# A change to a kernel

A Trainium2 kernel in raw Bass. Each change is traced through the code before it is run; then its result is given, and at the end why.

## The inputs

From the reference program:

~~~python
D_MODEL = 1024
BATCH = 1
SEQ = 256
DEPTH = 1
D_MIX = D_MODEL
EPS = 1e-6
NEG = -1e30
FORCE = 1e6
F_FLOOR = 1e-30
NSA_HEADS = 8
NSA_KV_GROUPS = 2
NSA_HD = 64
CMP_LEN = 32
CMP_STRIDE = 16
CMP_HID = 256
SEL_BLOCK = 64
SEL_TOPK = 16
SEL_QBLOCK = 32
WINDOW = 512
WIN_QBLOCK = 128
HG_HEADS = 4
HG_DK = 128
HG_DV = 128
HG_CHUNK = 64
D_FF = 2752
NSA_WIDTH = NSA_HEADS * NSA_HD
HG_WIDTH = HG_HEADS * HG_DV
KV_W = NSA_KV_GROUPS * NSA_HD
IN_SIZES = (NSA_WIDTH, KV_W, KV_W, KV_W, KV_W, KV_W, KV_W, NSA_HEADS * 3,
            HG_HEADS * HG_DK, HG_HEADS * HG_DK, HG_WIDTH, HG_WIDTH)
IN_COLS = sum(IN_SIZES)
IN_SPLITS = tuple(int(v) for v in np.cumsum(IN_SIZES)[:-1])
DEPTH_2 = 2
N_A = DEPTH_2 // 2
N_B = DEPTH_2 - N_A
PLE_DIM = 256
FOX_HEADS = 16
FOX_HEAD_DIM = D_MODEL // FOX_HEADS
FOX_IN = 3 * D_MODEL + FOX_HEADS
FOX_GATE_BIAS = 3.0
MLA_HEADS = 16
QK_NOPE_DIM = 128
QK_ROPE_DIM = 64
V_HEAD_DIM = 128
Q_LORA_RANK = 384
KV_LORA_RANK = 256
ROPE_THETA = 10000.0
def setup_inputs(seed=0):
    out = dict(first_inputs(seed))
    for name, value in second_inputs(seed + 1).items():
        if name != "x":
            out[name + "_2"] = value
    return out
def setup_inputs(seed=0):
    import zlib
    import numpy as np
    out = dict(_drawn_inputs(seed))
    spreads = {}
    factors = {'ffn1_norm': 5.764,
     'mix_norm': 4.595,
     'cmp_pos_k': 8.0,
     'cmp_pos_v': 22.148,
     'hgrn_out_norm': 7.341,
     'ffn2_norm': 8.0,
     'final_norm': 2.926,
     'ple_b_gate_2': 8.0,
     'fox_b_f_2': 44.448,
     'mla_q_norm_2': 8.0,
     'kv_norm_2': 8.0}
    for name, (base, spread) in spreads.items():
        noise = np.random.default_rng([zlib.crc32(name.encode()), seed]).standard_normal(out[name].shape)
        drawn = base * np.exp(spread * noise) if base else spread * noise
        out[name] = __import__('jax').numpy.asarray(drawn.astype(out[name].dtype))
    for name, factor in factors.items():
        out[name] = (out[name] * factor).astype(out[name].dtype)
    return out
~~~

## The kernel

This version passes the check below. Parts that the changes do not touch are left out, as marked.

~~~python
from contextlib import ExitStack
import numpy as np
import concourse.bass as bass
from concourse import mybir
F32 = mybir.dt.float32
F32R = mybir.dt.float32r
ALU = mybir.AluOpType
ACTF = mybir.ActivationFunctionType
AX_X = mybir.AxisListType.X
P = 128
SEQ = 256
TB = SEQ // P
D = 1024
KD = D // P
RMS_EPS = 1e-6
LN_EPS = 1e-5
ALPHA = (2 * 2) ** 0.25
MASKED = -1e30
FF_TILES = 22
GU = KD * 2 * P
# ... lines 21 to 36 left out
FOX_H = 16
# ... lines 38 to 41 left out
CHUNK = 3072
RAW_SLOTS = 4
# ... lines 44 to 79 left out
        self.engine = engine
        self.seen = {}
    def wait_ge(self, sem, value):
        if value > self.seen.get(id(sem), 0):
            self.engine.wait_ge(sem, value)
            self.seen[id(sem)] = value
# ... lines 86 to 94 left out
class Chunk:
    def __init__(self, name, source, cols, cuts, by_pool, at):
        self.name, self.source, self.cols, self.at = name, source, cols, at
        self.pieces = list(zip(cuts, cuts[1:]))
        self.by_pool = by_pool
        self.packed = False
        self.slot = self.landed = self.pair = self.before = None
        self.hi_at = self.lo_at = self.pool_at = None
def weight_stream(t):
    def cuts(name, i, cols):
        part = lambda n: tuple(cols * j // n for j in range(n + 1))
# ... lines 106 to 112 stand in the diff
            return (0, GU // 2, GU, cols)
        if name in ("ple0_g1", "ple1_g1") and i == 0:
            return (0, GU // 2, GU, cols)
        if (name == "fox_qk" and i >= 2) or (name == "fox_o1" and i == 0):
            return part(4)
        if (name == "mla_up" and i >= 2) or (name == "mla_o1" and i == 0):
            return part(6)
        return (0, cols // 4 * 2, cols)
# ... lines 121 to 127 stand in the diff
    behind_cmp = {("hg_fq", 2): 0, ("hg_fq", 3): 1, ("hg_v", 0): 2, ("hg_v", 1): 3}
    for name in ("ffn_a", "nsa_a", "nsa_v", "hg_g", "hg_fq", "hg_v", "nsa_b", "nsa_c", "w_out1", "w_out2",
                 "ffn_b", "ffn_c", "fox_f", "fox_v", "fox_qk", "fox_o1", "fox_o2", "ffn_d", "ple0_p",
                 "ple0_g1", "ple0_g2", "ffn_e", "kv_down1", "kv_down2", "mla_dq", "mla_up", "mla_o1", "mla_o2",
                 "ffn_f", "ple1_p", "ple1_g1", "ple1_g2"):
        for i in range(t[name].shape[0]):
# ... lines 134 to 136 left out
            chunks[-1].packed = name in ("ffn_a", "ffn_b") and i == FF_TILES - 1
    landed = [0] * RAW_SLOTS
    split = []
    for i, c in enumerate(chunks):
        c.slot = i % RAW_SLOTS
        landed[c.slot] += 16
        c.landed = landed[c.slot]
        if not c.pieces:
            continue
        c.pair = len(split) % 2
        c.before = split[-2] if len(split) >= 2 else None
        split.append(i)
    order = [(i, j) for i in split for j in range(len(chunks[i].pieces))]
    for name in FFN:
        at = first[name]
        down = (at, len(chunks[at].pieces) - 1)
# ... lines 153 to 157 left out
    hi = lo = pool = 0
    for i, c in enumerate(chunks):
        c.hi_at, c.lo_at, c.pool_at = ([0] * len(c.pieces) for _ in range(3))
    for i, j in order:
        c = chunks[i]
        hi += 1
        if j < c.by_pool:
# ... lines 165 to 168 left out
    return chunks, first, place
HELD = (2, 2, 2, 4, 4, 4)
# ... lines 171 to 179 stand in the diff
def build(nc, t, out):
    with ExitStack() as ctx:
        def sb(name, shape, dt=F32, on=ctx):
            return on.enter_context(nc.sbuf_tensor(name, shape, dt))
        def sem(name):
            return ctx.enter_context(nc.semaphore(name))
        pe, act, dve, pool, sp = (Line(e) for e in (nc.tensor, nc.scalar, nc.vector, nc.gpsimd, nc.sync))
        chunks, first, place = weight_stream(t)
        w_landed = [sem(f"w_landed_{i}") for i in range(RAW_SLOTS)]
# ... lines 189 to 191 left out
        out_gain_landed, cmp_landed, kvq_landed, ple_landed, out_landed = (
            sem(n) for n in ("out_gain_landed", "cmp_landed", "kvq_landed", "ple_landed", "out_landed"))
# ... lines 194 to 196 left out
        acc_made, added, squared, rooted, normed, turned, xT_hi_made, xT_lo_made, x_scaled = (
            sem(n) for n in ("acc_made", "added", "squared", "rooted", "normed", "turned", "xT_hi_made", "xT_lo_made",
                             "x_scaled"))
        minus_half_made, mean_made = sem("minus_half_made"), sem("mean_made")
        gate_up_made, gate_summed, silu_made, h_made, h_hi_made, h_lo_made, down_made = (
            sem(n) for n in ("gate_up_made", "gate_summed", "silu_made", "h_made", "h_hi_made", "h_lo_made", "down_made"))
        act_own, dve_own = Own(act, sem("act_own")), Own(dve, sem("dve_own"))
        raw = [sb(f"w_raw{i}", [P, CHUNK]) for i in range(RAW_SLOTS)]
        w_hi = [sb(f"w_hi{i}", [P, CHUNK], F32R) for i in range(2)]
        w_lo = [sb(f"w_lo{i}", [P, CHUNK], F32R) for i in range(2)]
        x = sb("x", [P, TB, D])
        xn = sb("xn", [P, TB, D])
        with ExitStack() as lent:
            lent_x = sb("lent_x", [P, 2 * KD * SEQ], on=lent)
        xT = sb("xT", [P, KD, 2, SEQ], F32R)
        xT_hi, xT_lo = xT[:, :, 0, :], xT[:, :, 1, :]
        gains = sb("gains", [P, 2 * D])
        const = sb("const", [P, N_CONST])
        sig = [sb(f"ff_silu{i}", [P, SEQ]) for i in range(2)]
        up_sum = sb("ff_up", [P, SEQ])
        with ExitStack() as lent:
            lent_h = sb("lent_h", [P, 4 * SEQ], on=lent)
        hT_hi = [sb(f"hT_hi{i}", [P, SEQ], F32R) for i in range(2)]
        hT_lo = [sb(f"hT_lo{i}", [P, SEQ], F32R) for i in range(2)]
        with ExitStack() as held:
            sb("held_below", [P, HELD_AT // 4], on=held)
            held_hi, held_lo = (sb(f"held_w_{n}", [P, 2, D], F32R, held) for n in ("hi", "lo"))
            sb("held_between", [P, 776], on=held)
            hT_hi += [sb(f"held_hT_hi{i}", [P, SEQ], F32R, held) for i in range(2)]
            hT_lo += [sb(f"held_hT_lo{i}", [P, SEQ], F32R, held) for i in range(2)]
        row_sums = sb("row_sums", [P, TB, 2])
        square_sums = sb("square_sums", [P, TB, 2])
        minus_mean = sb("minus_mean", [P, TB])
        rstd = sb("rstd", [P, TB])
        expo = sb("minus_half", [P, 1])
        small = sb("small", [P, 64])
# ... lines 233 to 243 left out
        def downs_signalled(f):
            return sum(FF_TILES - n for n in HELD[:f])
        def freed(i, upto):
            c = chunks[i]
            at = c.at
            if c.name in FFN:
                f = FFN.index(c.name)
                if upto <= GU:
                    return gate_up_made, FF_TILES * f + at + 1
                if at < FF_TILES - HELD[f]:
                    return down_made, downs_signalled(f) + at + 1
                return acc_made, 4 * FFN_NORM[f]
            return {
# ... lines 257 to 260 left out
                "fox_o1": (out_used, 3 + at), "fox_o2": (acc_made, 20),
                "ple0_p": (proj_made, 4), "ple0_g1": (out_used, 5 + at), "ple0_g2": (acc_made, 28),
                "kv_down1": (mla_tile, 2), "kv_down2": (mla_tile, 4), "mla_dq": (mla_tile, 6),
                "mla_up": (mla_tile, 14 + 8 * at), "mla_o1": (out_used, 7 + at), "mla_o2": (acc_made, 36),
                "ple1_p": (proj_made, 8), "ple1_g1": (out_used, 12 + at), "ple1_g2": (acc_made, 44),
            }[c.name]
# ... lines 267 to 273 stand in the diff
                units = raw[c.slot][:, a:b].rearrange("p (g u) -> p g u", u=P)[:, :, 0:64]
                return units, [w[c.pair][:, a // 2:b // 2].rearrange("p (g u) -> p g u", u=64) for w in (w_hi, w_lo)]
# ... lines 276 to 282 stand in the diff
            a, b = c.pieces[piece]
            act.wait_ge(w_landed[c.slot], c.landed)
            if is_held(c, piece):
                f = FFN.index(c.name)
# ... lines 287 to 292 stand in the diff
                act.wait_ge(*freed(c.before, b))
            src, (hi, _) = split_views(c, piece)
            nc.scalar.activation(hi, src, ACTF.Copy).then_inc(w_hi_made, 1)
        def split_lo(i, piece):
            c = chunks[i]
            dve.wait_ge(w_hi_made, c.hi_at[piece])
            src, (hi, lo) = split_views(c, piece)
            nc.vector.tensor_tensor(lo, src, hi.bitcast(F32), ALU.subtract).then_inc(w_lo_made, 1)
        def split_lo_pool(i):
            c = chunks[i]
            for piece in range(c.by_pool):
                a, b = c.pieces[piece]
                pool.wait_ge(w_hi_made, c.hi_at[piece])
                nc.gpsimd.tensor_tensor(w_lo[c.pair][:, a:b], raw[c.slot][:, a:b], w_hi[c.pair][:, a:b].bitcast(F32),
                                        ALU.subtract).then_inc(w_lo_pool_made, 1)
        def wait_split(line, i, a=0, b=CHUNK):
            c = chunks[i]
            for j, (p, q) in enumerate(c.pieces):
                if p < b and q > a:
                    if j < c.by_pool:
# ... lines 313 to 324 left out
        def feature_major_twice(o, hi, lo, col):
            for k in range(KD):
# ... lines 327 to 329 left out
                ins = nc.tensor.matmul(o, hi[:, c], xT[:, k, :, :], start=(k == 0), stop=(k == KD - 1))
# ... lines 331 to 351 left out
        def pe_turn(n, src, pieces=range(4)):
            for p in pieces:
                b, half = piece_of(n, p)
                k0, bank = 4 * half, psum[4 + 2 * b + half]
                if n not in BY_BLOCKS:
                    pe_warm(({9: 20}.get(n, 13 if n >= 4 else 10), 3, 2, 0)[p])
                pe.wait_ge(normed, 4 * n + p + 1)
                for i in range(4):
                    ins = nc.tensor.transpose(bank[:, i * P:(i + 1) * P], src[:, b, (k0 + i) * P:(k0 + i + 1) * P], ident)
                ins.then_inc(turned, 1)
        def pe_first(n, src, i, tiles):
# ... lines 363 to 371 left out
            def of_low(ks, signal=None):
                for j, o in enumerate(tiles):
                    for k in ks:
                        c = slice((len(tiles) * k + j) * P, (len(tiles) * k + j + 1) * P)
                        ins = nc.tensor.matmul(o, hi[:, c], xT_lo[:, k, :], start=False, stop=(k == KD - 1))
# ... lines 377 to 379 left out
            def products(signal=None):
                pe_turn(n, src, (0, 1, 2))
                pe.wait_ge(xT_hi_made, 4 * n + front_pieces(n))
                of_high(front)
                pe_turn(n, src, (3,))
# ... lines 385 to 391 left out
        def by_two_sums(f, i):
            return i < FF_TILES - 1 and (i > 0 or FFN_INPUT[f] in BY_FIRST_BLOCK)
        def summed_tiles(f, i):
            return sum(by_two_sums(g, j) for g in range(f + 1) for j in range(FF_TILES) if g < f or j <= i)
        def ff_banks(f, i):
            by_block = FFN_INPUT[f] in BY_FIRST_BLOCK
# ... lines 398 to 400 left out
            width = SEQ if i == FF_TILES - 1 else 2 * SEQ
            return psum[at][:, 0:width], psum[at + 1][:, 0:width]
        def hT_of(f, i):
            return i % 2 if i < FF_TILES - 2 or HELD[f] == 2 else 2 + i % 2
        def block_tokens(n, i, width, o, b, a_hi, a_lo):
            hi, lo = w_hi[chunks[i].pair], w_lo[chunks[i].pair]
            wait_split(pe, i)
            for k in range(KD):
# ... lines 409 to 412 left out
            for k in range(KD):
                pe.wait_ge(xT_lo_made, 4 * n + 2 * b + 1 + k // 4)
                ins = nc.tensor.matmul(o, a_lo[:, k, tok_of(b)], hi[:, width * k:width * (k + 1)], start=False, stop=(k == KD - 1))
            return ins
# ... lines 417 to 423 stand in the diff
                    for k in range(KD):
                        pe.wait_ge(xT_lo_made, 4 * n + 2 * b + 1 + k // 4)
# ... lines 426 to 428 left out
                        ins = nc.tensor.matmul(both, hi[:, w], xT[:, k, :, tok_of(b)], start=(k == 0), stop=(k == KD - 1))
# ... lines 430 to 432 left out
            def gate_up(i):
                c = at + i
# ... lines 435 to 440 stand in the diff
                    return
                if i == 0:
                    pe_first(n, src, c, (gate, up))().then_inc(gate_up_made, 1)
                    return
                wait_split(pe, c, 0, GU)
                if i >= 3:
                    pe.wait_ge(h_made, FF_TILES * f + i - 1)
                if i < FF_TILES - 1:
                    feature_major_twice(gate, hi, lo, lambda k: 2 * P * k)
                    feature_major_twice(up, hi, lo, lambda k: 2 * P * k + P).then_inc(gate_up_made, 1)
                    return
                if chunks[c].packed:
                    feature_major(gate, hi, lo, lambda k: P * k, KD, xT_hi, xT_lo, range(KD)).then_inc(gate_up_made, 1)
                    return
                feature_major(gate, hi, lo, lambda k: 2 * P * k, KD, xT_hi, xT_lo, range(KD))
                feature_major(up, hi, lo, lambda k: 2 * P * k + P, KD, xT_hi, xT_lo, range(KD)).then_inc(gate_up_made, 1)
            def down(i, b, halves=(0, 1)):
                c, s = at + i, hT_of(f, i)
                wait_split(pe, c, GU, FF_COLS)
                pe.wait_ge(h_lo_made, FF_TILES * f + i + 1)
                r = slice(0, 64 if chunks[at + i].packed else P)
                if s >= 2:
                    hi, lo = held_hi[r, i % 2, :], held_lo[r, i % 2, :]
                else:
                    hi, lo = (w[chunks[c].pair][r, GU:FF_COLS] for w in (w_hi, w_lo))
                return [token_major(psum[2 * b + half][:, :], hi, lo, lambda j: 512 * half, 512, (0,),
                                    lambda k: hT_hi[s][r, :], lambda k: hT_lo[s][r, :], b, i == 0, i == FF_TILES - 1)
                        for half in halves]
            held = FF_TILES - HELD[f]
            for i in range(FF_TILES):
# ... lines 471 to 474 left out
                elif i > held and HELD[f] > 2:
                    down(i - 1, 0)
            if HELD[f] == 2:
                down(FF_TILES - 2, 1)
                down(FF_TILES - 2, 0)
                for b in range(TB):
                    for ins in down(FF_TILES - 1, b):
# ... lines 482 to 484 left out
            for ins in down(FF_TILES - 1, 0):
                ins.then_inc(acc_made, 1)
            down(held, 1, (1,))
            for i in range(held + 1, FF_TILES - 1):
                down(i, 1)
            for ins in down(FF_TILES - 1, 1):
                ins.then_inc(acc_made, 1)
        def pe_out(names, a_hi, a_lo, k_tiles, per, signal=None, banks=(0, 1, 2, 3), by_blocks=False, begun=False,
                   ahead=lambda c, b, half: None):
            todo = [first[name] + i for name in names for i in range(t[name].shape[0])]
            last = len(todo) - 1
            together = last - 1 if by_blocks else last + 1
            turns = [(c, b) for c in range(together) for b in range(TB)]
            turns += [(c, b) for b in range(TB) for c in range(together, last + 1)]
            for c, b in turns:
                i = todo[c]
                wait_split(pe, i)
                ks = list(range(c * per, min(c * per + per, k_tiles)))
                for half in range(2):
                    ahead(c, b, half)
                    ins = token_major(psum[banks[2 * b + half]][:, :], w_hi[chunks[i].pair], w_lo[chunks[i].pair],
                                      lambda j: D * j + 512 * half, 512, ks, a_hi, a_lo, b,
                                      c == 0 and not begun, c == last)
                    if c == last:
                        ins.then_inc(signal or acc_made, 1)
                if c != last and b == TB - 1:
                    ins.then_inc(out_used, 1)
        def pe_features(i, tiles, signal, a_hi=None, a_lo=None, k_tiles=KD, n=None, col=None):
# ... lines 513 to 518 left out
        def pe_tokens(i, width, tiles, signal):
            wait_split(pe, i)
            for b, (o, free) in enumerate(tiles):
                pe.wait_ge(*free)
                token_major(o, w_hi[chunks[i].pair], w_lo[chunks[i].pair], lambda k: width * k, width, range(KD),
                            lambda k: xT_hi[:, k, :], lambda k: xT_lo[:, k, :], b, True, True).then_inc(signal, 1)
        def act_squares(n, src, mean, blocks=range(TB)):
            for b in blocks:
                for half in range(2):
                    if n == 0:
                        act.wait_ge(x_landed[b], 16)
                    elif mean:
# ... lines 531 to 537 stand in the diff
                    else:
                        aside = xn[:, b, half_of(half)]
                    ins = nc.scalar.activation(aside, src[:, b, half_of(half)], ACTF.Square,
                                               bias=minus_mean[:, b:b + 1] if mean else 0.0,
                                               accum_out=square_sums[:, b, half:half + 1])
                ins.then_inc(squared, 1)
# ... lines 544 to 547 left out
        def act_turn(n, pieces=range(4)):
            for p in pieces:
                hi, _, got = turned_views(n, p)
                act.wait_ge(turned, 4 * n + p + 1)
                nc.scalar.activation(hi, got, ACTF.Copy).then_inc(xT_hi_made, 1)
# ... lines 553 to 555 left out
        def behind_ffn(f):
            nxt = first[FFN[f]] + FF_TILES
            late = {"ffn_a": 1, "ffn_d": 1, "ffn_f": 1}.get(FFN[f], 2)
            return [(nxt, 0), (nxt, 1)], [(nxt + 1, j) for j in range(late)]
        def act_ffn(f, aside=lambda: None, later=lambda: None):
            at, n0 = first[FFN[f]], FF_TILES * f
            def activate(i):
# ... lines 563 to 568 left out
                else:
                    act.wait_ge(gate_up_made, n0 + i + 1)
# ... lines 571 to 576 left out
                elif i >= 2:
# ... lines 578 to 580 left out
            for i in range(FF_TILES - 1):
                if i or FFN[f] != "ffn_c":
# ... lines 583 to 597 left out
        def act_split(i, a=0, b=None):
            for piece in range(a, len(chunks[i].pieces) if b is None else b):
                split_hi(i, piece)
# ... lines 601 to 625 left out
        def dve_ln_apply(n, b, c):
# ... lines 627 to 639 left out
        def dve_turn(n, apply, eps, before_last=lambda: None):
            for p in range(4):
                b, half = piece_of(n, p)
                if p < 2:
                    dve_mean(n, b, eps)
                if p == 3:
                    before_last()
                apply(n, b, half_of(half))
                if p >= 1:
                    dve_low(n, p - 1)
            dve_low(n, 3)
        def dve_norm_blocks(n, add, root=lambda: None, second=lambda: None, between=lambda: None):
            centred = {}
            for b in range(TB):
                add(b)
                dve.wait_ge(gains_landed, 16 * (n + 1))
                dve.wait_ge(mean_made, 2 * (n - 4) + b + 1)
                for half in range(2):
                    c = half_of(half)
                    centred[half] = dve_own.step(nc.vector.scalar_tensor_tensor(
                        xn[:, b, c], x[:, b, c], minus_mean[:, b:b + 1], gains[:, c], ALU.add, ALU.mult))
                dve_mean(n, b, LN_EPS)
                (root, second)[b]()
                dve.wait_ge(rooted, 2 * n + b + 1)
                for half in range(2):
                    c = half_of(half)
                    dve_own.wait(centred[half])
                    nc.vector.scalar_tensor_tensor(x[:, b, c], xn[:, b, c], rstd[:, b:b + 1], gains[:, D + c.start:D + c.stop],
                                                   ALU.mult, ALU.add).then_inc(normed, 1)
                if b == 0:
                    between()
        def dve_lows(n, b):
            dve_low(n, 2 * b)
            dve_low(n, 2 * b + 1)
        def dve_ffn(f, aside=lambda: None, later=lambda: None):
            at, n0 = first[FFN[f]], FF_TILES * f
            def activate(i):
                s, z = i % 2, hT_of(f, i)
                gate, up = ff_banks(f, i)
                if by_two_sums(f, i):
                    dve.wait_ge(gate_up_made, n0 + i + 1)
# ... lines 681 to 709 left out
        def dve_split(i, a=0, b=None):
            for piece in range(a, len(chunks[i].pieces) if b is None else b):
                split_lo(i, piece)
# ... lines 713 to 788 left out
        def pe_mixer():
# ... lines 790 to 795 left out
            def compressed(n):
# ... lines 797 to 801 left out
                pe.wait_ge(w_landed[c.slot], c.landed)
# ... lines 803 to 916 left out
            def rest(c, b, half):
# ... lines 918 to 938 left out
        def act_mixer():
# ... lines 940 to 1022 left out
            def output_hi(u):
                h, b = units[u]
                act.wait_ge(hg_out_turned, u + 1)
                nc.scalar.activation(oT_hi[:, KD - HG + h, tok_of(b)], psum[6][:, 0:P], ACTF.Copy).then_inc(hg_hi_made, 1)
# ... lines 1027 to 1079 left out
        def dve_mixer():
# ... lines 1081 to 1155 left out
            def right(h):
# ... lines 1157 to 1159 left out
                for l in range(8):
                    dst, src = runs(m[:, l, :], l)[:, :, 1, :], runs(v, l)[:, :, 1, :]
# ... lines 1162 to 1253 left out
        def pool_mixer():
            nc.gpsimd.memset(blocks[:, :, :, GROUPS * NB:N_CMP], 0.0).then_inc(pads_zeroed, 1)
            def left(h):
                m, v = decayed[h], hk[:, h, :]
                pool.wait_ge(decays_made, h + 1)
                for l in range(8):
                    dst, src = runs(m[:, l, :], l)[:, :, 0, :], runs(v, l)[:, :, 0, :]
# ... lines 1261 to 1281 left out
        def pe_turn_weights(s, a):
            pe.wait_ge(att_p, a + 1)
            pe.wait_ge(att_pT, a - 1 if a < FOX_H else a)
# ... lines 1285 to 1287 left out
        def pe_values(o, value, pT, a):
            pe.wait_ge(att_pT, a + 1)
            pe.wait_ge(att_lo, a - 1 if a < FOX_H else a)
# ... lines 1291 to 1324 left out
        ones_made, log_made, cum_made, neg_made, cum_turned, q_cum_made, key_bias_made = (
            sem(n) for n in ("ones_made", "log_made", "cum_made", "neg_made", "cum_turned", "q_cum_made", "key_bias_made"))
        with ExitStack() as scope:
            def ft(name, shape, dt=F32):
                return sb("fox_" + name, shape, dt, scope)
            fox_hi, fox_lo = ft("oT_hi", [P, KD, SEQ], F32R), ft("oT_lo", [P, KD, SEQ], F32R)
# ... lines 1331 to 1336 stand in the diff
            fox_s = [ft(f"s{i}", [P, 3 * P]) for i in range(3)]
            fox_pT = [ft(f"pT{i}", [P, 3 * P]) for i in range(2)]
            fox_nm = [ft(f"nm{i}", [P, 2]) for i in range(3)]
            fox_sums = [ft(f"sums{i}", [P, 2]) for i in range(3)]
        N_PAIRS = FOX_H // 2
# ... lines 1342 to 1345 left out
        def pe_fox():
# ... lines 1347 to 1352 left out
            for b in range(TB):
                ins = nc.tensor.transpose(psum[5][:, b * FOX_H:(b + 1) * FOX_H], cum[:, tok_of(b)], ident[0:FOX_H, 0:FOX_H])
# ... lines 1355 to 1357 left out
            def project(p, part):
# ... lines 1359 to 1364 left out
                feature_major(psum[part][:, 0:SEQ], w_hi[chunks[i].pair], w_lo[chunks[i].pair], lambda k: (2 * k + part) * P,
                              KD, xT_hi, xT_lo, range(KD)).then_inc(fox_tile, 1)
# ... lines 1367 to 1404 left out
            def rest(c, b, half):
# ... lines 1406 to 1408 left out
                    pe.wait_ge(fox_qk_made, 2 * N_PAIRS)
                elif (c, b) == (0, 1):
                    turn_pair(N_PAIRS - 1)
# ... lines 1412 to 1418 stand in the diff
                    act.wait_ge(fox_tile, 2 + 2 * i + b)
                    nc.scalar.activation(xn[:, b, i * SEQ:(i + 1) * SEQ], psum[7 - b][:, 0:SEQ], ACTF.Copy).then_inc(fox_v_made, 1)
            act.wait_ge(fox_tile, 1)
            act.wait_ge(small_landed, 16)
            nc.scalar.activation(z_f[:, :], psum[0][0:FOX_H, 0:SEQ], ACTF.Identity, bias=small[0:FOX_H, HG + 1:HG + 2]).then_inc(fox_f_made, 1)
# ... lines 1424 to 1445 left out
            for p in range(N_PAIRS + 1):
# ... lines 1447 to 1457 left out
                if p >= 1:
                    act.wait_ge(att_valued, 2 * p)
                    nc.scalar.activation(fox_hi[:, p - 1, :], pair_bank(p - 1), ACTF.Copy).then_inc(att_hi, 2)
                if p + 1 < N_PAIRS:
                    act_split(first["fox_qk"] + p + 2, 2, 4)
# ... lines 1463 to 1469 stand in the diff
            dve_own.wait(dve_own.step(nc.vector.scalar_tensor_tensor(z_f[:, :], z_f[:, :], 0.0, spare[:, :], ALU.min, ALU.subtract)))
            dve.wait_ge(ones_made, 1)
# ... lines 1472 to 1474 left out
            dve_split(first["fox_v"] + 2)
            dve.wait_ge(cum_turned, 1)
            nc.vector.tensor_copy(q_cum[:, :, :].rearrange("p b h -> p (b h)"), psum[5][:, 0:TB * FOX_H]).then_inc(q_cum_made, 1)
            dve_split(first["fox_v"] + 3)
            dve_split(first["fox_qk"])
            dve_split(first["fox_qk"] + 1)
            def add_bias(h):
                s = fox_s[h % 3]
                dve.wait_ge(att_scored, h + 1)
                dve.wait_ge(key_bias_made, h + 1)
# ... lines 1485 to 1489 left out
            for p in range(N_PAIRS + 1):
# ... lines 1491 to 1495 left out
                if p + 1 < N_PAIRS:
                    dve_split(first["fox_qk"] + p + 2, 0, 2)
                if p < N_PAIRS:
                    dve_normalise(fox_s[(2 * p + 1) % 3], fox_sums[(2 * p + 1) % 3], 2 * p + 1)
                if p >= 1:
                    dve.wait_ge(att_hi, 2 * p)
                    nc.vector.tensor_tensor(fox_lo[:, p - 1, :], pair_bank(p - 1), fox_hi[:, p - 1, :].bitcast(F32),
                                            ALU.subtract).then_inc(att_lo, 2)
                if p + 1 < N_PAIRS:
# ... lines 1505 to 1510 stand in the diff
            for h in range(FOX_H):
                kc = k_cum[:, h * SEQ:(h + 1) * SEQ]
                pool.wait_ge(cum_in_landed, 16)
# ... lines 1514 to 1520 stand in the diff
        with ExitStack() as scope:
            def lt(name, shape, dt=F32):
                return sb("mla_" + name, shape, dt, scope)
# ... lines 1524 to 1527 left out
            o2_hi, o2_lo = lt("oT_hi", [P, KD, SEQ], F32R), lt("oT_lo", [P, KD, SEQ], F32R)
# ... lines 1529 to 1537 left out
        A0 = FOX_H
# ... lines 1539 to 1548 left out
        def mla_out(h):
            hi, lo = (xT_hi, xT_lo) if h < KD else (o2_hi, o2_lo)
            return hi[:, h % KD, :], lo[:, h % KD, :]
        def pe_shared_kv():
            pe_tokens(first["kv_down1"], KL, [(psum[b][:, 0:KL], (added, 4 * 7 + 2)) for b in range(TB)], mla_tile)
            pe_turn(8, x, (0, 1))
            pe_features(first["kv_down2"], [(psum[2 + j][:, 0:SEQ], (added, 4 * 7 + 4)) for j in range(2)], mla_tile)
            pe_turn(8, x, (2, 3))
        def pe_mla():
# ... lines 1558 to 1631 left out
            def rest(c, b, half):
# ... lines 1633 to 1644 left out
        def act_latents(js):
            for j in js:
                src, dst, _, tile = latents[j]
                act.wait_ge(mla_tile, tile)
                act.wait_ge(normed, 4 * 8 + 4)
                nc.scalar.activation(dst, src, ACTF.Square, accum_out=lat_stat[:, j, 0:1]).then_inc(lat_squared, 1)
# ... lines 1651 to 1704 left out
        def dve_latents(js):
# ... lines 1706 to 1709 left out
            for j in js:
                src, dst, gain, _ = latents[j]
                dve.wait_ge(lat_rooted, j + 1)
                dve.wait_ge(kvq_landed, 32)
                nc.vector.scalar_tensor_tensor(dst, src, lat_stat[:, j, 1:2], gain, ALU.mult, ALU.mult).then_inc(lat_made, 1)
# ... lines 1715 to 1785 left out
        def pe_ple_project(layer):
            e, n = ple[layer], PLE_NORM[layer]
            def ahead(c, b, half):
# ... lines 1789 to 1791 left out
            pe.wait_ge(h_made, FF_TILES * (6 if layer else 4))
# ... lines 1793 to 1795 left out
        def pe_ple_gate(layer):
# ... lines 1797 to 1801 left out
            def ahead(c, b, half):
# ... lines 1803 to 1818 left out
            pe_out((f"ple{layer}_g1", f"ple{layer}_g2"), lambda k: xT_hi[:, k, :], lambda k: xT_lo[:, k, :], KD, 3,
                   by_blocks=True, ahead=ahead, begun=True)
# ... lines 1821 to 1849 left out
            nc.vector.tensor_tensor(e["lo"][:, :, :], e["pT"][:, :, :], e["hi"][:, :, :].bitcast(F32), ALU.subtract).then_inc(pT_lo_made, 1)
# ... lines 1851 to 1874 left out
        def sp_program():
            def load(i):
                c = chunks[i]
                left = i - RAW_SLOTS
                if left >= 0:
                    if chunks[left].name == "cmp_w1":
                        sp.wait_ge(hid_tile, chunks[left].at + 1)
                    else:
                        wait_split(sp, left)
                nc.sync.dma_start(raw[c.slot][:, 0:c.cols], c.source).then_inc(w_landed[c.slot], 16)
            def loads(a, b):
                for i in range(a, b):
                    load(i)
            def load_gains(n):
                sp.wait_ge(normed, 4 * n)
# ... lines 1890 to 1894 left out
            loads(0, RAW_SLOTS)
# ... lines 1896 to 1901 left out
            loads(RAW_SLOTS, first["ffn_b"] + 1)
            sp.wait_ge(gram_made, 12)
            sp.wait_ge(cross_made, 3)
            loads(first["ffn_b"] + 1, first["ffn_b"] + 2)
            sp.wait_ge(gram_made, 16)
            sp.wait_ge(cross_made, 4)
            load_gains(2)
            loads(first["ffn_b"] + 2, first["ffn_b"] + RAW_SLOTS)
            load_gains(3)
            loads(first["ffn_b"] + RAW_SLOTS, first["ffn_c"] + RAW_SLOTS)
            load_gains(4)
            loads(first["ffn_c"] + RAW_SLOTS, first["fox_f"] + RAW_SLOTS + 1)
            load_gains(5)
            loads(first["fox_f"] + RAW_SLOTS + 1, first["fox_v"] + RAW_SLOTS + 2)
            sp.wait_ge(neg_made, 1)
            nc.sync.dma_start(t["cum_scratch"], spare[:, :]).then_inc(cum_out_landed, 16)
            sp.wait_ge(cum_out_landed, 16)
# ... lines 1919 to 1928 stand in the diff
            nc.sync.dma_start(kvq_gain[:, 0:KL], t["gains"][12:13, 0:KL].to_broadcast([P, KL])).then_inc(kvq_landed, 16)
            nc.sync.dma_start(kvq_gain[:, KL:KL + QL], t["gains"][13:14, 0:QL].to_broadcast([P, QL])).then_inc(kvq_landed, 16)
            loads(first["ffn_e"] + RAW_SLOTS, first["mla_up"] + RAW_SLOTS)
            load_gains(9)
            loads(first["mla_up"] + RAW_SLOTS, first["ffn_f"] + RAW_SLOTS)
# ... lines 1934 to 1936 left out
            loads(first["ffn_f"] + RAW_SLOTS, len(chunks))
            load_gains(11)
            for b, c, pieces in ((0, slice(0, D), 2), (1, half_of(0), 3), (1, half_of(1), 4)):
                sp.wait_ge(normed, 4 * 11 + pieces)
                nc.sync.dma_start(out[tok_of(b), c], x[:, b, c]).then_inc(out_landed, 16)
            sp.wait_ge(out_landed, 3 * 16)
# ... lines 1943 to 1958 left out
        def act_program():
            act_squares(0, x, False)
            act_turn(0, (0, 1))
            act_split(first["ffn_a"], 0, 2)
            act_turn(0, (2, 3))
            act_split(first["ffn_a"], 2, 4)
            act_ffn(0, act_lower_bound)
            act_squares(1, x, False)
            act_turn(1)
            act_mixer()
            act_squares(2, x, False)
            act_turn(2)
            act_ffn(1)
            act_squares(3, x, False)
            act_turn(3)
            act_ffn(2, lambda: act_scale(3))
# ... lines 1975 to 1982 stand in the diff
            act_ple_sigmoid(0, 0)
            act_squares(7, x, True, (0,))
            act_ple_sigmoid(0, 1)
            act_turn(7, (0, 1))
            act_squares(7, x, True, (1,))
            act_turn(7, (2, 3))
            act_ffn(4, lambda: act_scale(7))
            act_squares(8, x, True)
            act_split(first["mla_dq"], 0, 1)
            act_turn(8, (0, 1))
            act_split(first["mla_dq"], 1)
            act_latents((0, 1))
            act_turn(8, (2, 3))
            act_mla()
            act_squares(9, x, True)
            act_turn(9)
            act_ffn(5, lambda: act_scale(9), lambda: act_ple_input(1))
            act_ple_gate(1)
            for b in range(TB):
                act_ple_sigmoid(1, b)
                act_squares(11, x, True, (b,))
        def dve_program():
            to_xn = lambda n, b, c: dve_rms_apply(n, b, c, xn)
            in_place = lambda n, b, c: dve_rms_apply(n, b, c, x)
            def add_block(n, b, scale=0.5):
                dve_add(n, b, scale)
                if n >= 4:
                    dve_minus_mean(n, b)
            def add_blocks(n, scale):
                for b in range(TB):
                    add_block(n, b, scale)
            def rest_of(f):
                return lambda: [split_lo(i, piece) for i, piece in behind_ffn(f)[1][1:]]
# ... lines 2016 to 2018 left out
            dve_turn(0, to_xn, RMS_EPS, lambda: dve_split(first["ffn_a"], 0, 2))
            dve_split(first["ffn_a"], 2, 4)
            dve_ffn(0, dve_lower_bound)
            add_blocks(1, 0.5)
            dve_turn(1, to_xn, RMS_EPS)
            dve_mixer()
            add_blocks(2, 1.0)
            dve_turn(2, to_xn, RMS_EPS)
            dve_ffn(1)
            add_blocks(3, 0.5)
            dve_turn(3, in_place, RMS_EPS)
            dve_ffn(2)
# ... lines 2031 to 2038 stand in the diff
            dve_norm_blocks(7, lambda b: add_gated(0, 7, b), second=lambda: dve_lows(7, 0))
            dve_lows(7, 1)
            dve_ffn(4)
            dve_norm_blocks(8, lambda b: add_block(8, b), rest_of(4))
            dve_split(first["mla_dq"], 0, 1)
            dve_lows(8, 0)
            dve_split(first["mla_dq"], 1)
            dve_latents((0, 1))
            dve_lows(8, 1)
            dve_mla()
            add_blocks(9, 1.0)
            dve_turn(9, dve_ln_apply, LN_EPS)
            dve_ffn(5, later=lambda: dve_ple_input(1))
            dve_ple_gate(1)
            dve_norm_blocks(11, lambda b: add_gated(1, 11, b))
# ... lines 2054 to 2079 left out
def ffn_chunks(w_gu, w_down):
    f = w_down.shape[0]
    pad = FF_TILES * P - f
    wide = lambda w: np.concatenate([w, np.zeros((D, pad), np.float32)], 1)
    gate = rows_of(wide(w_gu[:, :f])).reshape(P, KD, FF_TILES, 1, P)
    up = rows_of(wide(w_gu[:, f:])).reshape(P, KD, FF_TILES, 1, P)
# ... lines 2086 to 2088 left out
def k_chunks(w, per=3):
# ... lines 2090 to 2092 left out
    rest = r[:, n * per:].reshape(1, P, -1)
# ... lines 2094 to 2106 left out
    nq, kc, vc, ks, vs, kw, vw, gl, hq, hf, hi, hg = (w[:, e - s:e] for e, s in zip(ends, sizes))
# ... lines 2108 to 2178 left out
~~~

## The check

Each version is built for the chip and then run in the instruction-level simulator with its race detector on. The run must end, and the outputs must be finite and agree with the reference within bounds. A version can fail by a data race, a semaphore race, a deadlock, NaN or inf, wrong values, a read of memory that it has not written, or a refusal by the build. The simulator fills memory that was never written with NaN and refuses most reads of bytes that still belong to an earlier tile. The race detector takes semaphore waits and drains, with what follows from them, as order. Queue order serves between TensorE's matmuls and transposes, except in the row-tile case below; on another engine it does not order a compute instruction's write after an earlier compute instruction's read, whatever the distance. It also counts as data races, when nothing orders them, two engines on one PSUM bank and 32-partition quadrant, reads included; two matmuls from different row tiles of one tiling mode into one bank and quadrant; and two Pool instructions in which different Q7 cores both read or both write the same 16 partitions, the cores being counted from each operand's start partition. A wait on an engine's compute instruction covers its earlier compute instructions. Most reads of SBUF or PSUM bytes last written under another tensor's name are refused, padding included.

## Change 1, to the kernel above

~~~diff
--- before.py
+++ after.py
@@ -106,7 +106,7 @@
         if name.startswith("ffn"):
             if i:
                 return (0, GU // 2, GU, FF_COLS)
-            if name in ("ffn_c", "ffn_e"):
+            if name in ("ffn_c", "ffn_d", "ffn_e"):
                 return (0, GU // 2, GU, FF_COLS)
             return (0, GU // 4, GU // 2, 3 * GU // 4, GU, FF_COLS)
         if name == "nsa_a":
@@ -121,7 +121,7 @@
     chunks, first, place = [], {}, {}
     def take(name, i):
         n, _, cols = t[name].shape
-        by_pool = 4 if i == 0 and name in ("ffn_b", "ffn_d", "ffn_f") else 0
+        by_pool = 4 if i == 0 and name in ("ffn_b", "ffn_f") else 0
         place[name, i] = len(chunks)
         first.setdefault(name, len(chunks))
         chunks.append(Chunk(name, t[name][i, :, :], cols, cuts(name, i, cols) if name != "cmp_w1" else (), by_pool, i))
@@ -171,9 +171,9 @@
 HELD_AT = 29824
 FFN = ("ffn_a", "ffn_b", "ffn_c", "ffn_d", "ffn_e", "ffn_f")
 FFN_NORM = (1, 3, 4, 6, 8, 10)
-BY_BLOCKS = (6, 7, 8, 10)
+BY_BLOCKS = (5, 6, 7, 8, 10)
 FFN_INPUT = (0, 2, 3, 5, 7, 9)
-BY_FIRST_BLOCK = (7,)
+BY_FIRST_BLOCK = (5, 7)
 PLE_NORM = (6, 10)
 PROJECTED = (0, 1, 6, 7)
 N_TURNED = 11
@@ -267,7 +267,11 @@
         def is_held(c, piece):
             return c.name in FFN and HELD[FFN.index(c.name)] > 2 and c.at >= FF_TILES - 2 and c.pieces[piece][0] >= GU
         def is_ahead(c, piece):
-            return c.name == "ffn_e" and c.at == 0 and c.pieces[piece][1] <= GU
+            return c.name in ("ffn_d", "ffn_e") and c.at == 0 and c.pieces[piece][1] <= GU
+        def ahead_views(c):
+            if c.name == "ffn_d":
+                return [fox_ahead[:, i, :] for i in range(2)]
+            return [w.rearrange("p i d -> p (i d)") for w in (held_hi, held_lo)]
         def split_views(c, piece):
             a, b = c.pieces[piece]
             if c.packed and b <= GU:
@@ -276,7 +280,7 @@
             if is_held(c, piece):
                 return raw[c.slot][:, a:b], [w[:, c.at % 2, :] for w in (held_hi, held_lo)]
             if is_ahead(c, piece):
-                return raw[c.slot][:, a:b], [w.rearrange("p i d -> p (i d)")[:, a:b] for w in (held_hi, held_lo)]
+                return raw[c.slot][:, a:b], [w[:, a:b] for w in ahead_views(c)]
             return raw[c.slot][:, a:b], [w[c.pair][:, a:b] for w in (w_hi, w_lo)]
         def split_hi(i, piece):
             c = chunks[i]
@@ -287,6 +291,8 @@
                 act.wait_ge(acc_made, 4 * FFN_NORM[f - 1])
                 if FFN_INPUT[f] in BY_FIRST_BLOCK:
                     act.wait_ge(gate_up_made, FF_TILES * f + 1)
+            elif is_ahead(c, piece) and c.name == "ffn_d":
+                act.wait_ge(key_bias_made, FOX_H)
             elif is_ahead(c, piece):
                 act.wait_ge(acc_made, 4 * FFN_NORM[FFN.index(c.name) - 1])
             elif c.before is not None:
@@ -417,7 +423,7 @@
         def pe_ffn(f, n, src):
             at = first[FFN[f]]
             def first_tile(b):
-                hi, lo = (w.rearrange("p i d -> p (i d)") for w in (held_hi, held_lo))
+                hi, lo = ahead_views(chunks[at])
                 wait_split(pe, at, 0, GU)
                 for j, o in enumerate(ff_banks(f, 0)):
                     both = o.rearrange("p (two s) -> p two s", two=2)[:, :, tok_of(b)]
@@ -435,6 +441,8 @@
                 hi, lo = w_hi[chunks[c].pair], w_lo[chunks[c].pair]
                 gate, up = ff_banks(f, i)
                 if i == 0 and n in BY_FIRST_BLOCK:
+                    if n != 7:
+                        pe_turn(n, src, (0, 1))
                     first_tile(0)
                     pe_turn(n, src, (2, 3))
                     first_tile(1).then_inc(gate_up_made, 1)
@@ -531,7 +539,7 @@
                         act.wait_ge(mean_made, 2 * (n - 4) + b + 1)
                     else:
                         act.wait_ge(added, 4 * (n - 1) + 2 * b + half + 1)
-                    if n in (7, 8, 11):
+                    if n in (5, 7, 8, 11):
                         aside = psum[6 + half][:, :]
                     elif n in PLE_NORM:
                         aside = xT_hi[:, 4 * half:4 * half + 4, tok_of(b)]
@@ -1331,6 +1339,8 @@
             fox_q = [ft(f"q{i}", [P, SEQ]) for i in range(2)]
             fox_k = [ft(f"k{i}", [P, SEQ]) for i in range(2)]
             z_f, ones, cum, spare = (ft(n, [FOX_H, SEQ]) for n in ("f", "ones", "cum", "spare"))
+            with ExitStack() as lent:
+                fox_ahead = sb("fox_ahead", [P, 2, GU], F32R, lent)
             k_cum = ft("k_cum", [P, FOX_H * SEQ])
             q_cum = ft("q_cum", [P, TB, FOX_H])
             key_bias = [ft(f"bias{i}", [P, 3 * P]) for i in range(2)]
@@ -1412,7 +1422,7 @@
                     pair_values(N_PAIRS - 1)
                 if b == 0:
                     pe.wait_ge(att_lo, min(2 * (3 * c + 3), FOX_H))
-            pe_out(("fox_o1", "fox_o2"), lambda k: fox_hi[:, k, :], lambda k: fox_lo[:, k, :], KD, 3, ahead=rest)
+            pe_out(("fox_o1", "fox_o2"), lambda k: fox_hi[:, k, :], lambda k: fox_lo[:, k, :], KD, 3, by_blocks=True, ahead=rest)
         def act_fox():
             def copy_values(i):
                 for b in range(TB):
@@ -1463,7 +1473,7 @@
                     copy_projected(p + 1, 1)
             act_split(first["fox_o1"] + 1)
             act_split(first["fox_o2"])
-            act_split(first["ffn_d"], 0, 4)
+            act_split(first["ffn_d"], 0, 2)
         def dve_fox():
             dve_split(first["fox_v"] + 1)
             dve.wait_ge(log_made, 1)
@@ -1505,6 +1515,7 @@
                     dve_split(first["fox_qk"] + p + 2, 2, 4)
             dve_split(first["fox_o1"] + 1)
             dve_split(first["fox_o2"])
+            dve_split(first["ffn_d"], 0, 2)
         def pool_fox():
             nc.gpsimd.memset(ones[:, :], 1.0).then_inc(ones_made, 1)
             pool.wait_ge(const_landed, 16)
@@ -1514,7 +1525,6 @@
                 pool.wait_ge(att_biased, 2 * h - 2)
                 nc.gpsimd.tensor_tensor(key_bias[h % 2][:, 0:P], cst("causal")[:, 0:P], kc[:, 0:P], ALU.add)
                 nc.gpsimd.tensor_tensor(key_bias[h % 2][:, P:3 * P], cst("causal")[:, P:3 * P], kc, ALU.add).then_inc(key_bias_made, 1)
-            split_lo_pool(first["ffn_d"])
         mla_tile, mla_copied, rope_made, k_rope_made = (sem(n) for n in ("mla_tile", "mla_copied", "rope_made", "k_rope_made"))
         lat_squared, lat_mean, lat_rooted, lat_made, lat_turned, lat_hi, lat_lo = (
             sem(n) for n in ("lat_squared", "lat_mean", "lat_rooted", "lat_made", "lat_turned", "lat_hi", "lat_lo"))
@@ -1919,10 +1929,12 @@
             nc.sync.dma_start(k_cum[:, :], t["cum_scratch"].rearrange("h s -> (h s)").unsqueeze(0).to_broadcast(
                 [P, FOX_H * SEQ])).then_inc(cum_in_landed, 16)
             loads(first["fox_v"] + RAW_SLOTS + 2, first["ffn_d"] + RAW_SLOTS)
+            loads(first["ffn_d"] + RAW_SLOTS, first["ffn_d"] + RAW_SLOTS + 2)
             load_gains(6)
+            sp.wait_ge(gate_up_made, FF_TILES * 3 + 1)
             nc.sync.dma_start(ple[0]["pT"][:, :, :], t["pT"][0, :, :, :]).then_inc(ple_landed, 16)
             nc.sync.dma_start(ple[0]["bias"][:, :], t["gains"][14:15, 0:D].to_broadcast([P, D])).then_inc(ple_landed, 16)
-            loads(first["ffn_d"] + RAW_SLOTS, first["ple0_p"] + RAW_SLOTS + 2)
+            loads(first["ffn_d"] + RAW_SLOTS + 2, first["ple0_p"] + RAW_SLOTS + 2)
             load_gains(7)
             loads(first["ple0_p"] + RAW_SLOTS + 2, first["ffn_e"] + RAW_SLOTS)
             load_gains(8)
@@ -1975,8 +1987,10 @@
             act_squares(4, x, True)
             act_turn(4)
             act_fox()
-            act_squares(5, x, True)
-            act_turn(5)
+            act_squares(5, x, True, (0,))
+            act_turn(5, (0, 1))
+            act_squares(5, x, True, (1,))
+            act_turn(5, (2, 3))
             act_ffn(3, lambda: act_scale(5), lambda: act_ple_input(0))
             act_ple_gate(0)
             act_split(first["ffn_e"], 0, 2)
@@ -2031,8 +2045,12 @@
             add_blocks(4, 0.5)
             dve_turn(4, dve_ln_apply, LN_EPS)
             dve_fox()
-            add_blocks(5, 1.0)
-            dve_turn(5, dve_ln_apply, LN_EPS)
+            def add_fox(b):
+                add_block(5, b, 1.0)
+                if b:
+                    dve_lows(5, 0)
+            dve_norm_blocks(5, add_fox)
+            dve_lows(5, 1)
             dve_ffn(3, later=lambda: dve_ple_input(0))
             dve_ple_gate(0)
             dve_split(first["ffn_e"], 0, 2)
~~~

### Trace

1. Hunks in order.
- Cuts: ffn_d chunk 0 gets 3 pieces instead of 5. `by_pool` drops ffn_d.
- BY_BLOCKS and BY_FIRST_BLOCK gain 5.
- `is_ahead` admits ffn_d, and `ahead_views` gives `fox_ahead` for it. `split_views` uses these views, and `split_hi` waits `key_bias_made` for them.
- `first_tile` reads `ahead_views`. `gate_up(0)` adds `pe_turn(n, src, (0, 1))` for n != 7.
- `act_squares`: n=5 spills into psum[6], psum[7].
- New `fox_ahead` [P, 2, GU] F32R, lent over what follows `spare`.
- fox `pe_out` runs by blocks. ACT splits 2 pieces of ffn_d 0, DVE does the lows, and Pool's split is removed.
- SP: two loads move before `load_gains(6)`, and a wait on `gate_up_made` 67 precedes the PLE loads.
- ACT does squares and turns per block. DVE uses `dve_norm_blocks(5, add_fox)`.

2. Bytes of `fox_ahead`. GU = 8*2*128 = 2048, so it takes 2*2048*4 = 16384 bytes per partition. It is lent and returned just before `k_cum` (16*256*4 = 16384 bytes), so it covers exactly `k_cum`. The scope does not grow. The name resolves when the programs run, after `build` has bound it.

3. Can a split overwrite `k_cum` while it is read? Its printed readers are the Pool adds through `kc`. The last of the 16 trips increments `key_bias_made` to 16, and ACT waits `act.wait_ge(key_bias_made, FOX_H)` before the hi write. That wait covers the broadcast DMA too, because Pool waits `cum_in_landed`. DVE writes the lo half only after `w_hi_made`, so it inherits the order.

4. Written before read, under one name? Pieces (0,1024) and (1024,2048) fill both rows [:, 0, :] and [:, 1, :]. PE runs `wait_split(pe, at, 0, GU)`, and with `by_pool` 0 both pieces are DVE counts. The order of splits is fox_o1+1, fox_o2, ffn_d pieces 0 and 1, the same in ACT and DVE, so `hi_at` and `lo_at` agree with what is issued. The rearranging of the down piece (lines 153 to 157) is left out; its printed start uses `len(pieces) - 1`, so it adapts to 3 pieces.

5. Who next writes those bytes? `held_below` puts `held_w` 29824 bytes above its base, in space that later scopes reuse, so it may overlap `fox_ahead`. Held splits for f=3 wait only acc_made 16, which precedes fox. But FFN_INPUT[3]=5 is now in BY_FIRST_BLOCK, so `act.wait_ge(gate_up_made, FF_TILES * f + 1)` applies with value 67, after both `first_tile` calls. Held hT tiles 20 and 21 depend on later gate_up results. The PLE DMAs could also land there, and `sp.wait_ge(gate_up_made, FF_TILES * 3 + 1)` orders them after PE's reads. DVE's reads of hi come earlier still, through `w_lo_made`.

6. Does the SP order deadlock? SP now loads ffn_d+4 and ffn_d+5 first, needing chunks 0 and 1 fully split. Chunks 2 and 3 are loaded by the preceding `loads`. Chunk 0's down piece has before = fox_o1 at 1, so it waits out_used 4. Chunk 1 has before = fox_o2, so it waits acc_made 20. Both come from `pe_out`. `gate_up_made` 67 needs first_tile(1), which needs gains 5 (loaded before) and ffn_d chunk 0. No printed wait for that tile depends on gains 6 or the PLE data, so SP proceeds.

7. `pe_out` with last = 2, together = 1: turns are (0,0), (0,1), (1,0), (2,0), (1,1), (2,1). `rest` at (2,0) waits att_lo min(18,16) = 16. Is the last pair's value product issued before that? `turn_pair` and `pair_values(N_PAIRS - 1)` stand together under (0,1), before (2,0), so yes. fox_o2's split needs fox_o1 at 0 freed, out_used 3, incremented after (0,1). fox_o1 at 1 and fox_o2 then occupy the two pairs together, and neither must be freed for (1,1). out_used still gains 2; acc_made still goes 17 to 20 in block order.

8. Norm 5 by hand. DVE adds block 0 and raises mean_made to 3. ACT squares block 0, and DVE normalises, bringing normed to 22. PE, after all of `pe_out`, turns pieces 0 and 1; ACT copies them. DVE's `add_fox(1)` first adds block 1 and makes mean 4, then runs lows 0 and 1, which need ACT's turn of block 0. ACT performs that turn before its block-1 squares, so there is no cycle. PE's `first_tile(0)` then finds xT_lo_made 21 and 22. Block 1 follows with normed 23 and 24, lows 2 and 3, and first_tile(1).

9. Piece order. `first_tile` waits `4 * n + 2 * b + 1 + k // 4`, which presumes block-major pieces. `dve_norm_blocks` increments normed block by block. `piece_of` is left out, but 5 joins BY_BLOCKS, beside 7, which takes the same path.

10. Bank checks. Squares of n=5 are fp32, 512 columns, one bank each, legal for ScalarE. While ACT writes banks 6 and 7, PE writes 0 to 3 in `pe_out` or, during block 1's squares, the banks of `first_tile(0)`, whose number is left out. Fox's last pair bank was read before att_lo 16, which PE awaited before acc_made. PE writes bank 6 for piece 2 only after normed 23, which follows block 1's squares. `pe_warm` is skipped for n=5. DVE's block-0 add reads banks 0 and 1 while PE writes 2 and 3, which are other banks; the Trainium skill's PSUM page makes bank × quadrant the unit of collision.

11. Accumulation in the first tile. Two token blocks share a bank, and block 1's start clears bits bank-wide. The PSUM page says only bits are cleared, not data. Block 0's sums are complete when first_tile(1) begins, so nothing is lost. `ff_banks`' number is left out; `by_two_sums` and the width follow BY_FIRST_BLOCK generically.

12. Buffers. `xn` held fox values; DVE writes it after acc_made, later than every PE value product. ACT's and DVE's xT writes follow `turned`, later than the fox projections on PE. load_gains(6) waits normed 24, after both blocks' gain reads. The removed Pool split takes no wait that another engine relies on, since DVE's counts replace `w_lo_pool_made`.

13. Weighing. No printed line leads to a fault. The riskiest access is `fox_ahead`, lying over `k_cum` and possibly under the held weights and PLE input; `act.wait_ge(key_bias_made, FOX_H)` and the waits for gate_up_made 67 close it. The remaining doubt lies in left-out lines such as `ff_banks`, `piece_of` and `act_ffn`. The forecast is that the version passes.

Verdict before the run: it passes the check (chance of passing: 81 in 100).

### Result

The version passed the check. It also gave the right result on a Trainium2 chip.

## Why change 1 passed

A near version failed with a data race:

~~~text
RaceCondition: Single-core race (core 0)
WRITE(ple0_bias) without proper synchronization with prior op READ(fox_ahead) which is PE instruction #4987, but this WRITE is only synchronized with PE instructions through #4986. The current op is SDMA packets on HWDGE queue of SP (qSPDynamicHW) engines 0,1,2,3,4,5,6,7,8,9,10,11,12,13,14,15 (#123 on engine 0).
Prior Instruction I-6369 :  PE Matmult wait:S[xT_lo_made]>=21 out=[dt.float32@bank0_set:[[512, 128], [256, 2], [1, 128]]] in=[dt.float32r@xT_set:[[4096, 128], [256, 2], [1, 128]], dt.float32r@fox_ahead_set:[[4096, 128], [1, 128]]] start_tensor_calc=True stop_tensor_calc=False tile_size=(128, 128) tile_position=(0, 0) 
[cut]
~~~

From that version to this one:

~~~diff
--- before.py
+++ after.py
@@ -1930,8 +1930,10 @@
                 [P, FOX_H * SEQ])).then_inc(cum_in_landed, 16)
             loads(first["fox_v"] + RAW_SLOTS + 2, first["ffn_d"] + RAW_SLOTS)
+            loads(first["ffn_d"] + RAW_SLOTS, first["ffn_d"] + RAW_SLOTS + 2)
             load_gains(6)
+            sp.wait_ge(gate_up_made, FF_TILES * 3 + 1)
             nc.sync.dma_start(ple[0]["pT"][:, :, :], t["pT"][0, :, :, :]).then_inc(ple_landed, 16)
             nc.sync.dma_start(ple[0]["bias"][:, :], t["gains"][14:15, 0:D].to_broadcast([P, D])).then_inc(ple_landed, 16)
-            loads(first["ffn_d"] + RAW_SLOTS, first["ple0_p"] + RAW_SLOTS + 2)
+            loads(first["ffn_d"] + RAW_SLOTS + 2, first["ple0_p"] + RAW_SLOTS + 2)
             load_gains(7)
             loads(first["ple0_p"] + RAW_SLOTS + 2, first["ffn_e"] + RAW_SLOTS)
~~~

The weak place is memory shared across scopes. `fox_ahead` is lent over `k_cum`, and the message shows that `ple0_bias` takes bytes of it as well.

The near version went from `load_gains(6)` straight to the PLE loads. `load_gains` waits for `normed` 24, which DVE can raise before PE multiplies by `fox_ahead`. That wait therefore covered PE only through #4986, likely the last transpose of block 0. The unordered read is #4987, with `S[xT_lo_made]>=21` and `start_tensor_calc=True`: the opening matmul of `first_tile(0)`.

Here `sp.wait_ge(gate_up_made, FF_TILES * 3 + 1)` stands before both PLE loads. Its value 67 comes from `first_tile(1).then_inc(gate_up_made, 1)`, the last matmul that reads `fox_ahead`. Matmuls complete in program order, as the Trainium skill's TensorE page states, so the wait covers both blocks' reads. Two weight loads moved ahead of the wait and need only chunks 0 and 1 split; `gate_up_made` 67 needs nothing that SP issues after the wait, so it closes no cycle.

At the other end, `act.wait_ge(key_bias_made, FOX_H)` keeps the first write behind Pool's last read of `k_cum`. The rule comes from the message: a DMA write must be ordered after the last read of its bytes.

The trace in hindsight. The forecast was right. Step 5 decided it: it saw that the PLE DMAs could land on `fox_ahead` and named the wait for 67 that closes it. Step 6 rightly found no cycle through that wait. The recount agrees: 16384 bytes for each of `fox_ahead` and `k_cum`, `gate_up_made` 67, `normed` 24, `xT_lo_made` 21 and 22, `out_used` 3 and 4.

Steps 4, 9, 10 and 11 rested partly on left-out lines: the piece order, `piece_of`, the last pair's bank and `ff_banks`. The pass settles these for the simulator, and the chip run gave the right result. The message also shows that this tile's opening matmul writes bank 0.

To carry over. When a weight tile is lent over a finished buffer, find every later tensor that may take the same bytes, DMA destinations in other scopes included. Check that each such write waits for the tile's last matmul, not merely for the normalisation before it.
